# A change to a kernel

A Trainium2 kernel in raw Bass. Each change is traced through the code before it is run; then its result is given, and at the end why.

## The inputs

From the reference program:

~~~python
D_MODEL = 1024
BATCH = 1
SEQ = 256
DEPTH = 1
HEAD_DIM = 64
ROT_DIM = HEAD_DIM // 4
ROPE_THETA = 500000.0
NORM_EPS = 1e-6
NEG_INF = -1e30
BIG = 1e30
A_HEADS = 8
A_BLOCK = 256
A_TOPK = 3
A_QBLOCK = 64
B_HEADS = 8
B_KV_HEADS = 2
B_GROUP = B_HEADS // B_KV_HEADS
CMP_LEN = 32
CMP_STRIDE = 16
CMP_HIDDEN = 256
SLC_BLOCK = 64
SLC_TOPN = 16
WINDOW = 512
B_QBLOCK = 64
PEER_HEADS = 8
PEER_NKEYS = 128
PEER_N = PEER_NKEYS * PEER_NKEYS
PEER_QDIM = 256
PEER_HALF = PEER_QDIM // 2
PEER_TOPK = 16
PEER_CHUNK = 128
A_WIDTH = A_HEADS * HEAD_DIM
B_WIDTH = B_HEADS * HEAD_DIM
B_KV_WIDTH = B_KV_HEADS * HEAD_DIM
N_BRANCH = 2
IN_COLS = 3 * A_WIDTH + B_WIDTH + 6 * B_KV_WIDTH + 3 * B_HEADS + N_BRANCH * D_MODEL
DEPTH_2 = 2
N_MIXERS = 2
N_ATTN_LAYERS = (DEPTH_2 + 1) // 2
N_POOL_LAYERS = DEPTH_2 // 2
GRID_W = 64
EPS = 1e-6
N_HEADS = D_MODEL // HEAD_DIM
N_KV_HEADS = 4
GQA_GROUP = N_HEADS // N_KV_HEADS
Q_BLOCK = 128
ROPE_THETA_2 = 10000.0
ROPE_PAIRS = HEAD_DIM // 4
def setup_inputs(seed=0):
    out = dict(first_inputs(seed))
    for name, value in second_inputs(seed + 1).items():
        if name != "x":
            out[name + "_2"] = value
    return out
def setup_inputs(seed=0):
    import zlib
    import numpy as np
    out = dict(_drawn_inputs(seed))
    spreads = {}
    factors = {'b_merge': 2.994,
     'a_q_g': 4.592,
     'a_k_g': 3.921,
     'b_q_g': 3.898,
     'b_kc_g': 6.066,
     'b_ks_g': 5.519,
     'b_kw_g': 5.397,
     'cmp_pos_k': 4.72,
     'cmp_k_b1': 8.0,
     'cmp_k_b2': 8.0,
     'cmp_v_b1': 5.614,
     'cmp_v_b2': 3.386,
     'attn_norm_2': 4.946,
     'attn_q_gain_2': 8.0,
     'attn_k_gain_2': 7.574,
     'xattn_norm_2': 7.773,
     'mem_norm_2': 5.405,
     'ffn_conv_b_2': 3.004}
    for name, (base, spread) in spreads.items():
        noise = np.random.default_rng([zlib.crc32(name.encode()), seed]).standard_normal(out[name].shape)
        drawn = base * np.exp(spread * noise) if base else spread * noise
        out[name] = __import__('jax').numpy.asarray(drawn.astype(out[name].dtype))
    for name, factor in factors.items():
        out[name] = (out[name] * factor).astype(out[name].dtype)
    return out
~~~

## The kernel

This version passes the check below. Parts that the changes do not touch are left out, as marked.

~~~python
from contextlib import ExitStack
import numpy as np
import concourse.bass as bass
from concourse import mybir
F32 = mybir.dt.float32
F32R = mybir.dt.float32r
U32 = mybir.dt.uint32
BF16 = mybir.dt.bfloat16
ALU = mybir.AluOpType
ACT = mybir.ActivationFunctionType
AXX = mybir.AxisListType.X
P = 128
S = 256
T = S // P
D = 1024
KD = D // P
HD = 64
# ... lines 18 to 29 left out
PEER_HEADS, NKEYS, TOPK = 8, 128, 16
# ... lines 31 to 37 left out
GRID_W = 64
UNIT_COLS = 1024
ROT = 16
RAW = 8
NSPLIT = 4
# ... lines 43 to 64 left out
UNIT = {name: n for n, name in enumerate(UNITS)}
CHOICE = UNIT[("xk", 0, 0)]
# ... lines 67 to 69 left out
FIRST2 = UNIT[("xk", 1, 0)]
PRELOAD = 96
# ... lines 72 to 81 stand in the diff
GATES_BEHIND = {("scores", 0): (0, 3), ("scores", 1): (3, 4), ("turns", 1): (4, 5), ("scores", 3): (5, 6), ("turns", 3): (6, 7),
# ... lines 83 to 86 left out
def bank_groups():
# ... lines 88 to 100 left out
    out += [(("pq", g), "a") for g in range(3)]
# ... lines 102 to 107 stand in the diff
    for i in range(DEPTH2):
# ... lines 109 to 119 left out
GROUPS = bank_groups()
GROUP = {name: q for q, (name, _) in enumerate(GROUPS)}
RING = 4
def freed(q):
    who = GROUPS[q][1]
    return who, sum(1 for _, w in GROUPS[:q + 1] if w == who)
FILLED = {"attn": 0, "ffn0": 1, "x1": 3}
NORMS = ["norm1", "mem", "norm2", "attn", "x0", "ffn0", "pool", "x1", "ffn1", "final"]
TURNS = ["norm1", "mem0", "norm2", "mem1", "attn", "x0", "ffn0", "x1", "ffn1"]
GAINS_OF = TURNS + ["pool"]
BY_FACTORS = ("norm1", "norm2", "ffn1")
FIRST_TURN = {0: (0, 0), 1: (1, 0), 2: (2, 0), 6: (2, 1), 3: (3, 0), 7: (3, 1), 4: (6, 0), 5: (7, 0)}
FIRST_SIGNALS = {0: 1, 1: 2, 2: 3, 6: 3, 3: 4, 7: 4, 4: 5, 5: 6}
IN_HALVES = 2
SPREAD = ("norm2", "ffn1")
# ... lines 135 to 139 left out
    def __init__(self, at=0):
        self.at = at
# ... lines 142 to 145 left out
IDENT, EPSC, GAINS, IOTA = SM.take(P), SM.take(1), SM.take(len(GAINS_OF) * KD), SM.take(NKEYS)
# ... lines 147 to 154 left out
def block_stack(nc: bass.Bass, x, mem, weights, expert_u, expert_v, small, layer1, band, wide_gains, out):
    with ExitStack() as ctx:
        def sb(name, shape, dt=F32):
            return ctx.enter_context(nc.sbuf_tensor(name, shape, dt))
        def sem(name):
            return ctx.enter_context(nc.semaphore(name))
# ... lines 161 to 163 left out
        HT_room = sb("HT", [P, 2 * KD * S + 128], F32R)
        wsplit = sb("wsplit", [P, NSPLIT, 2, UNIT_COLS], F32R)
        root_table = stat[:, 10:11]
# ... lines 167 to 172 stand in the diff
            at = HT_BEGINS.get(name, 0)
            return HT_room[:, at:at + 2 * KD * S].rearrange("p (b k s) -> p b k s", b=2, k=KD)
        HT = HT_at("norm1")
        ident = smalls[:, IDENT]
        iota = smalls[:, IOTA]
# ... lines 178 to 183 left out
        def tensor(scope, name, *dims, dt=F32):
            return scope.enter_context(nc.sbuf_tensor(name, [P, *dims], dt))
        def area(t, cols, *dims, dt=None):
            v = t[:, cols.take(int(np.prod(dims)))]
            if dt is not None:
                v = v.bitcast(dt)
            names = " ".join(f"d{i}" for i in range(len(dims)))
            sizes = {f"d{i}": d for i, d in enumerate(dims)}
            return v.rearrange(f"p ({names}) -> p {names}", **sizes) if len(dims) > 1 else v
        def f32(ap):
            return ap.bitcast(F32)
# ... lines 195 to 217 left out
        c.at = 20 * S
        rtmp1 = area(attn1, c, 2, T, 8, ROT)
        c.at = 20 * S
# ... lines 221 to 225 left out
        c.at = 20 * S + 2048
# ... lines 227 to 259 left out
        pick = tensor(choice, "pick", 16 * S + T * PEER_HEADS * 2 * NKEYS + 6500)
# ... lines 261 to 263 left out
        srep = area(pick, c, 2, NKEYS)
# ... lines 265 to 268 left out
        tv = area(pick, c, T, PEER_HEADS, TOPK)
        ti = area(pick, c, T, PEER_HEADS, TOPK, dt=U32)
        tab = area(pick, c, 2, T * PEER_HEADS * TOPK, dt=U32)
        ptab = area(pick, c, 4 * T * PEER_HEADS * TOPK // 2, dt=BF16).rearrange("p (a t k h) -> p a t k h", a=4, t=T, k=TOPK)
        at16 = area(pick, c, T * PEER_HEADS * TOPK, dt=BF16).rearrange("p (s n) -> p s n", s=2)
# ... lines 274 to 295 stand in the diff
        H2 = tensor(second, "H2", T, D)
        inner = ExitStack()
# ... lines 298 to 333 left out
            return head_block(n, NORMED, projq, sq1, hstat1)
# ... lines 335 to 342 stand in the diff
                return raw0[:, slot, :] if slot < 4 else raw1a[:, slot - 4, :]
            return raw1b[:, slot, :] if slot < 4 else raw0[:, slot - 4, :]
# ... lines 345 to 347 left out
        w_landed = [sem(f"w_landed{s}") for s in range(RAW)]
        w_hi, w_freed = sem("w_hi_made"), sem("w_freed")
        w_lo_up0 = sem("w_lo_of_first_up_by_pool")
        w_lo_key1 = sem("w_lo_of_second_key_by_pool")
        w_lo_out, w_lo_cmp = sem("w_lo_out_by_vector"), sem("w_lo_odd_of_compression_by_vector")
# ... lines 353 to 365 stand in the diff
        bank_full = sem("bank_full")
        bank_freed = {"a": sem("bank_freed_by_scalar"), "d": sem("bank_freed_by_vector")}
        norm_half = sem("norm_half")
        warm_made, first_turned = sem("warm_tile_made"), sem("first_turned")
        half_hi, half_lo = sem("first_half_of_unit_hi"), sem("first_half_of_unit_lo")
        norm_sq, norm_root, norm_h, norm_t = sem("norm_sq"), sem("norm_root"), sem("norm_h"), sem("norm_t")
        norm_a, norm_d = sem("norm_hi_by_scalar"), sem("norm_lo_by_vector")
# ... lines 373 to 381 left out
        last_gate_full, cmp_value = sem("last_gate_full"), sem("cmp_value")
# ... lines 383 to 388 stand in the diff
        a_w, a_v = sem("a_weighted"), sem("a_times_v")
# ... lines 390 to 395 left out
        def bank(name):
            return PS[4 + GROUP[name] % RING]
        def wait_full(eng, name):
            eng.wait_ge(bank_full, sum(1 for n, _ in GROUPS[:GROUP[name] + 1] if n[0] not in ("ya", "yb", "y2", "pt2", "yx", "xvb", "held", "mt") and n != ("mg", 7)))
        def wait_freed(eng, name):
            who, count = freed(GROUP[name])
            if who == "x":
                eng.wait_ge(xvb_out[name[1]], 1)
            elif who == "n":
                eng.wait_ge(norm_d, KD * TURNS.index("mem0") + 2 * (name[1] + 1))
            elif who == "m":
                eng.wait_ge(last_gate_made, 4)
            elif who == "t":
                eng.wait_ge(t_out, JOBS["self"] + 2 * (name[1] + 1))
            else:
                eng.wait_ge(bank_freed[who], count)
# ... lines 412 to 415 left out
        def lo_made(u):
# ... lines 417 to 433 left out
            return w_lo_even, u // 2 + 1 - (1 if u > UP0 else 0) - (0 if u < CHOICE else (FIRST2 - CHOICE) // 2)
        def wait_expert_slot(eng, u):
            if u - FIRST2 < 3:
# ... lines 437 to 449 stand in the diff
                "win": lambda: ("win", at[0], 3), "qkv": lambda: ("qkv", at[0], 3), "xv1": lambda: ("xv1", at[0], 3), "mg": lambda: ("mg", 2 * at[0] + 1),
# ... lines 451 to 456 left out
        def units_of_turn(name):
            first = {"norm1": ("win", 0, 0), "norm2": ("wq", 0), "attn": ("qkv", 0, 0), "x": ("xq",), "ffn": ("ffu",)}
            key = first.get(name) or first.get(name[:-1])
# ... lines 460 to 462 left out
        def turned_chunk(name, c):
            b, half = (c % 4, c // 4) if name in SPREAD else (c // 2, c % 2)
# ... lines 465 to 467 left out
        def first_chunk(c):
            b, half = FIRST_TURN[c]
# ... lines 470 to 473 left out
        def tok(t):
            return slice(t * P, (t + 1) * P)
# ... lines 476 to 552 left out
        def _(sp):
            def load(n, u):
                sp.dma_start(sb_raw(u), weights[n]).then_inc(w_landed[u % RAW], 16)
            def load_turns(n0, n1):
                with sp.Fori(n0 // RAW, n1 // RAW) as i:
                    for s in range(RAW):
                        made, count = lo_made(n0 + s - RAW)
                        sp.wait_ge(made, i * (RAW // 2) + (count - n0 // 2))
                        load(i * RAW + s, n0 + s)
            def load_units(u0, u1):
# ... lines 563 to 576 stand in the diff
                load(u, u)
            sp.dma_start(smalls[:, SMALL1:], small[:, SMALL1:]).then_inc(in_more, 16)
# ... lines 579 to 639 stand in the diff
                    sp.dma_start(X2[:, n - 4, :], park[0][:, (n - 4) * D:(n - 3) * D]).then_inc(in_x2, 16)
                elif n < 10:
# ... lines 642 to 648 stand in the diff
            for t in range(T):
                sp.wait_ge(v_parked[t], 16)
            load_units(n, n + RAW)
            sp.dma_start(kv_in[:, :, :], park[1:3].rearrange("w p d -> p w d")).then_inc(in_kv, 16)
# ... lines 653 to 655 left out
            sp.wait_ge(k_parked, 32)
# ... lines 657 to 667 left out
        def _(pe):
            state = {"frees": 0}
            def mm(out, lhsT, rhs, start, stop, **kw):
                ins = pe.matmul(out, lhsT, rhs, start=start, stop=stop, **kw)
                if state["frees"]:
                    ins.then_inc(w_freed, 1)
                    state["frees"] = 0
                return ins
# ... lines 676 to 690 left out
            def tiles_of(w, **sizes):
                return lambda part: w(part).rearrange("p (k n) -> p k n", **sizes)
            def open_bank(name):
                q = GROUP[name]
                if q >= RING:
                    wait_freed(pe, GROUPS[q - RING][0])
                return PS[4 + q % RING]
# ... lines 698 to 1133 left out
            for m in range(8):
# ... lines 1135 to 1144 left out
                elif hp < 3:
# ... lines 1146 to 1148 left out
                    ins.then_inc(bank_full, 1)
                if t == 1:
                    feature_groups(("pq",), ("wq",), queries_behind(hp), HT)
            feature_tile(open_bank(("xk", 0, 0))[:, S:2 * S], ("xk", 0, 1), memT).then_inc(bank_full, 1)
            feature_groups(("xk", 0), ("xk", 0), range(1, 4), memT)
            wide("xv0", ("xv", 0), memT, KD, lambda k: None)
            turn_by_banks(memN, lambda n: pe.wait_ge(wide_out, 4 * WIDE.index("xv0") + n + 1))
# ... lines 1156 to 1179 stand in the diff
                        ins = mm3(PS[4 + 2 * t + h][:, :], lambda a: wexp[:, s % 2, a, tok(t)],
                                  lambda b: wsplit[:, s, b, h * 512:(h + 1) * 512], start, stop, skip_group_check=True)
                        if stop:
                            ins.then_inc(wide_done, 1)
# ... lines 1184 to 1202 stand in the diff
                    open_bank(("xk", 1, g))
                b = bank(("xk", 1, g))
# ... lines 1205 to 1208 left out
                if c == 1:
                    ins.then_inc(bank_full, 1)
            pe.wait_ge(wide_out, 4 * WIDE.index("peer") + GROUP["xk", 1, 0] % RING + 1)
# ... lines 1212 to 1284 left out
        def _(pool):
            def lo_turn(i, n0, slots):
                for s in slots:
                    pool.wait_ge(w_hi, i * RAW + (s + 1))
# ... lines 1289 to 1295 stand in the diff
                for w in range(2):
# ... lines 1297 to 1303 left out
            for u in range(UP0, UP2):
                pool.wait_ge(w_hi, u + 1)
                pool.tensor_tensor(wsplit[:, u % NSPLIT, 1, :], sb_raw(u), f32(wsplit[:, u % NSPLIT, 0, :]),
# ... lines 1307 to 1330 stand in the diff
                               f32(wsplit[:, (FIRST2 + 1) % NSPLIT, 0, :]), ALU.subtract).then_inc(lo_made(FIRST2 + 1)[0], 1)
        @block.scalar
        def _(act):
            split, limit, halves = [0], [FIRST2], [0]
            def split_to(u1):
                for u in range(split[0], min(u1, limit[0])):
                    act.wait_ge(w_landed[u % RAW], 16 * (u // RAW + 1))
# ... lines 1338 to 1405 left out
            def copy_bank(name, dst, width=512, rows=P, scale=1.0):
                full(name)
                src = bank(name)[0:rows, 0:width]
                if len(dst.shape) == 3:
                    src = src.rearrange("p (a b) -> p a b", a=dst.shape[1])
                act.activation(dst, src, ACT.Copy, scale=scale).then_inc(bank_freed["a"], 1)
# ... lines 1412 to 1576 left out
            act.activation(kout[:, 1, :], bank(("xk", 0, 0))[:, S:2 * S], ACT.Copy).then_inc(bank_freed["a"], 1)
            for g in range(1, 4):
                copy_bank(("xk", 0, g), kout[:, 2 * g:2 * g + 2, :])
# ... lines 1580 to 1641 stand in the diff
            split_to(FIRST2 + 4)
# ... lines 1643 to 1645 left out
            act.dma_start(park[3][:, 0:512], kout2[:, 0:2, :].rearrange("p k s -> p (k s)")).then_inc(k_parked, 16)
# ... lines 1647 to 1724 left out
        def _(dve):
# ... lines 1726 to 1736 left out
            def link(ins):
                ins.then_inc(chain, 1)
                links[0] += 1
                dve.wait_ge(chain, links[0])
# ... lines 1741 to 1792 left out
            def copy_bank(name, dst, src):
                full(name)
                dve.tensor_copy(dst, src).then_inc(bank_freed["d"], 1)
# ... lines 1796 to 2110 left out
            def by_rank(ap):
                return ap.rearrange("p t h k -> p t k h")
# ... lines 2113 to 2134 left out
            def pick():
# ... lines 2136 to 2146 left out
                for s in range(2):
                    half = slice(s * T * P, (s + 1) * T * P)
# ... lines 2149 to 2151 left out
            def top16(values, spare, v, ix):
                link(dve.max(v[:, 0:8], values))
                dve.max_index(ix[:, 0:8], v[:, 0:8], values)
                link(dve.match_replace(spare, v[:, 0:8], values, LOW))
# ... lines 2156 to 2164 stand in the diff
                for h in range(2 * (m // 2), 2 * (m // 2) + 2):
# ... lines 2166 to 2179 left out
            dve.tensor_tensor(tv[:, :, :, :], tv[:, :, :, :], gsum[:, 0, :, :].unsqueeze(3).to_broadcast([P, T, 8, TOPK]),
                              ALU.subtract).then_inc(gate_less, 1)
            norm_out("mem1", memT)
            pick_positions()
            pick()
# ... lines 2185 to 2243 stand in the diff
            for t in range(T):
                for h in range(2):
                    wait_wide_done(dve, "peer", t, h)
                    o = X2[:, t, h * 512:(h + 1) * 512]
                    dve.tensor_tensor(o, o, PS[4 + 2 * t + h][:, :], ALU.add).then_inc(wide_out, 1)
# ... lines 2249 to 2287 left out
                            dve.tensor_tensor(o, o, bank(("py", t, g2))[:, :], ALU.add).then_inc(pool_done, 1)
# ... lines 2289 to 2350 left out
    at = np.cumsum([0, 512, 512, 512, 512, 128, 128, 128, 128, 128, 128, 24])
# ... lines 2352 to 2393 left out
    row, col = np.floor(pos / GRID_W).astype(np.float32), (pos % GRID_W).astype(np.float32)
    ang = np.stack([row[:, None] * inv, col[:, None] * inv], axis=1)
    rope2 = np.stack([np.cos(ang), np.sin(ang)]).reshape(2, T, P, 2, 16).transpose(2, 0, 1, 3, 4)
    tokens = np.arange(S)
# ... lines 2398 to 2451 left out
        args.append(nc.dram_tensor(name, v.shape, F32, kind="ExternalInput").ap())
# ... lines 2453 to 2456 left out
~~~

## The check

Each version is built for the chip and then run in the instruction-level simulator with its race detector on. The run must end, and the outputs must be finite and agree with the reference within bounds. A version can fail by a data race, a semaphore race, a deadlock, NaN or inf, wrong values, a read of memory that it has not written, or a refusal by the build. The simulator fills memory that was never written with NaN and refuses most reads of bytes that still belong to an earlier tile.

## Change 1, to the kernel above

~~~diff
--- before.py
+++ after.py
@@ -72,10 +72,10 @@
 ALONE, ALONE_END = FIRST2, len(UNITS)
 EARLY = 12
 BULK = NKEYS - EARLY
-SHIFT = 16
-ZEROED = 16
-ZERO_BEHIND = {53: 11, 64: 1, 68: 1, 72: 1, 76: 1, 80: 1}
-ROWS = NKEYS * NKEYS * S
+KEPT = 4
+TOGETHER = 4
+HOT_GROUPS = S // TOGETHER
+FIRST_HOT, HOT_SPAN = 2, 112
 QK_ORDER = (0, 4, 1, 5, 2, 3, 6)
 CMP_ROWS = B_HEADS * N_CMP
 TURNED_SLOTS = {"ab": 4, "self": 2}
@@ -102,6 +102,7 @@
     for hp in range(4):
         out += [(("sc", m), "a") for m in (2 * hp, 2 * hp + 1)] + [(("pq", g), "a") for g in queries_behind(hp)]
     out += [(("xk", 0, g), "a") for g in range(4)] + [(("ua", e), "a") for e in range(EARLY)]
+    out += [(("et", m), "aad"[m]) for m in range(3)]
     out += [(("xk", 1, 0), "a")]
     out += [(("qkv", n, t), "da"[t]) for n in range(3) for t in range(T)]
     out += [(("xv1", 0, t), "a") for t in range(T)]
@@ -167,6 +168,9 @@
         ropeg = sb("ropeg", [P, 2, 4, T, 2, 16])
         act_e = sb("act_e", [P, 2, S])
         wexp = sb("wexp", [P, 2, 2, S], F32R)
+        under_raw0 = ExitStack()
+        hot_a = under_raw0.enter_context(nc.sbuf_tensor("hot_a", [P, 2, TOGETHER, NKEYS], F32R))
+        under_raw0.close()
         raw0 = sb("raw0", [P, 4, UNIT_COLS])
         PS = [ctx.enter_context(nc.psum_tensor(f"bank{b}", [P, 512], F32)) for b in range(8)]
         def HT_at(name):
@@ -274,22 +278,38 @@
         i16b = area(pick, c, TOPK * T * PEER_HEADS, dt=BF16).rearrange("p (j s t h) -> p j s t h", j=TOPK, s=2, t=T)
         onehot16 = pq[:, :, :].rearrange("p a t -> p (a t)").bitcast(BF16).rearrange("p (j n) -> p j n", j=TOPK)
         ex = area(pick, c, 2, T, TOPK * PEER_HEADS)
+        tvk = area(pick, c, T, TOPK, PEER_HEADS)
         gsum = area(pick, c, 2, T, PEER_HEADS)
-        tokens_of = area(pick, c, T)
-        assert c.at <= pick.shape[1], (c.at, pick.shape)
         memT_flat = f32(memT[:, :, :, :]).rearrange("p a k s -> p a (k s)")
         choice.close()
         first.close()
         run = ExitStack()
-        acts = tensor(run, "acts", NKEYS, S)
+        gates = tensor(run, "gates", NKEYS, S)
         run.close()
+        eT_parts = wexp[:, :, :, :].rearrange("p a b t -> p (a b) t")
+        eT = f32(eT_parts)
+        hot_b = wsplit[:, 0, :, :].rearrange("p r (t b n) -> p r t b n", t=TOGETHER, b=2)
+        iota_bank, ones_bank = PS[2][:, 0:NKEYS], PS[3][:, :].rearrange("p (t n) -> p t n", t=TOGETHER)
+        diagonal, warm_tile = act_e[:, 0, 0:P], act_e[:, 1, 0:P]
         ropeg_flat = ropeg[:, :, :, :, :, :].rearrange("p a b c d e -> p (a b c d e)")
-        row_of, gate_of = ropeg_flat[:, 0:T * P].bitcast(U32), ropeg_flat[:, T * P:2 * T * P]
-        first_gate_rows = [f32(wexp[:, 1, n, :]) for n in range(2)]
-        gate_rows = [f32(HT_room[:, n * S:(n + 1) * S]) for n in range(4)]
-        diagonal, warm_tile, zeros = act_e[:, 0, 0:P], act_e[:, 1, 0:P], act_e[:, 1, :]
-        def block_of(n):
-            return (n + SHIFT) % NKEYS
+        a_slots = [act_e[:, 0, :], act_e[:, 1, :], ropeg_flat[:, 0:S], ropeg_flat[:, S:2 * S]]
+        a_rows = [f32(HT_room[:, n * S:(n + 1) * S]) for n in range(4)]
+        def hot_block(g):
+            return FIRST_HOT + g * HOT_SPAN // HOT_GROUPS
+        def hot_groups_at(m):
+            return [g for g in range(HOT_GROUPS) if hot_block(g) == m]
+        def hot_banks(g):
+            return [PS[4 + (2 * g + n) % 4] for n in range(2)]
+        def u_slot(n):
+            return n % 3 + 1
+        def u_raw(n):
+            return sb_raw(n) if n < RAW else raw0[:, u_slot(n), :]
+        def u_landed(n):
+            return (first_landed[n], 16) if n < RAW else (landed[u_slot(n)], 16 * ((n - RAW) // 3 + 1))
+        def v_block(e):
+            return (e + NKEYS - KEPT) % NKEYS
+        def v_landed(e):
+            return landed[e % 4], 16 * (e // 4 + 1 + sum(1 for n in range(RAW, NKEYS) if u_slot(n) == e % 4))
         second = ctx.enter_context(ExitStack())
         raw1b = tensor(second, "raw1b", 4, UNIT_COLS)
         X2 = tensor(second, "X2", T, D)
@@ -335,8 +355,7 @@
         def head_block2(n):
             return head_block(n, (N_HEADS + N_KV) * HD, qkv, sq2, hstat2)
         park = nc.dram_tensor("parked", (7, P, 2048), F32).ap()
-        gate_table = nc.dram_tensor("gate_table", (ROWS, 1), F32).ap()
-        gate_blocks = gate_table.rearrange("(i p t) o -> i p (t o)", p=P, t=S)
+        a_park = nc.dram_tensor("acts_parked", (NKEYS, P, S), F32).ap()
         def sb_raw(u):
             slot = u % RAW
             if u < FIRST2:
@@ -353,13 +372,11 @@
         w_lo_alone, ropeg_made = sem("w_lo_odd_by_vector"), sem("rope_gains_made")
         w_lo_win, ropeg1_made, qcol_made = sem("w_lo_win_by_vector"), sem("rope_gains_of_layer1"), sem("query_gains_made")
         w_lo_even, w_lo_odd, w_lo_choice = sem("w_lo_by_vector"), sem("w_lo_by_pool"), sem("w_lo_even_by_pool")
-        early_landed = [sem(f"early_landed{n}") for n in range(RAW)]
+        first_landed = [sem(f"first_u_landed{n}") for n in range(RAW)]
         landed = [sem(f"expert_landed{s}") for s in range(4)]
-        g_landed = [sem(f"gates_landed{s}") for s in range(4)]
-        e_hi = sem("expert_hi_made")
-        u_lo_first, u_lo = sem("first_u_lo_by_pool"), sem("u_lo_by_vector")
-        v_lo_even, v_lo_odd = sem("v_lo_even_by_vector"), sem("v_lo_odd_by_pool")
-        zeroed, scattered = sem("table_zeroed"), sem("gates_scattered")
+        a_landed = [sem(f"acts_landed{s}") for s in range(4)]
+        e_hi, u_lo, v_lo = sem("expert_hi_made"), sem("u_lo_by_pool"), sem("v_lo_by_vector")
+        a_parked = sem("acts_parked_again")
         x_parked, k_parked, v_parked = sem("x_parked"), sem("k_parked"), [sem(f"v_parked{t}") for t in range(T)]
         m_parked, in_memT = sem("memT_parked"), sem("in_memT")
         in_k1, in_memk, pool_scaled = sem("in_k1"), sem("in_memk"), sem("pool_scaled")
@@ -383,6 +400,8 @@
         xvb_full, xvb_out = sem("memory_values_full"), [sem("memory_values_out_by_scalar"), sem("memory_values_out_by_vector")]
         t_full, t_out, y_full = sem("probsT_full"), sem("probsT_out"), sem("y_full")
         gate_less, gate_exp, ex_done = sem("gate_less"), sem("gate_exp"), sem("experts_done")
+        et_hi, iota_made, ones_made = sem("gates_hi_by_scalar"), sem("iota_in_bank"), sem("ones_made")
+        hot_made, hot_full, hot_out = sem("hot_made"), sem("hot_full"), sem("hot_out")
         a_full, a_lo = sem("a_full"), sem("a_low_half_copied")
         a_sum, a_gelu = sem("a_halves_added"), sem("a_gelu")
         a_mul, a_hi = sem("a_times_gates"), sem("a_hi_made")
@@ -437,13 +456,6 @@
                 eng.wait_ge(a_v, NKEYS - 3 + u - FIRST2)
             else:
                 wait_wide_done(eng, "peer", T - 1, 1)
-        def u_lo_made(n):
-            return (u_lo_first, n + 1) if n < EARLY else (u_lo, n - EARLY + 1)
-        def v_lo_made(e):
-            return (v_lo_odd if e % 2 else v_lo_even), e // 2 + 1
-        def wait_first_units_used(eng):
-            for u in (CHOICE - 2, FIRST2 - 2, FIRST2 - 1):
-                eng.wait_ge(*lo_made(u))
         def units_to(name):
             kind, at = name[0], name[1:]
             last = {
@@ -563,14 +575,6 @@
                 for u in range(u0, u1):
                     sp.wait_ge(*lo_made(u - RAW))
                     load(u, u)
-                    clear(ZERO_BEHIND.get(u, 0))
-            cleared = [0]
-            def clear(n):
-                rows = ROWS // ZEROED
-                for c in range(cleared[0], cleared[0] + n):
-                    part = gate_table[c * rows:(c + 1) * rows, :].rearrange("(i p t) o -> p i (t o)", p=P, t=S)
-                    sp.dma_start(part, zeros.unsqueeze(1).to_broadcast([P, NKEYS // ZEROED, S])).then_inc(zeroed, 16)
-                cleared[0] += n
             for t in range(T):
                 sp.dma_start(X1[:, t, :], x[0, tok(t), :]).then_inc(in_x[t], 16)
             for u in range(4):
@@ -579,61 +583,63 @@
             sp.dma_start(consts1, layer1).then_inc(in_layer1, 16)
             for u in range(4, RAW):
                 load(u, u)
-            sp.wait_ge(warm_made, 1)
-            load_units(RAW, FIRST2)
+            load_units(RAW, CHOICE + RAW)
+            load_turns(CHOICE + RAW, FIRST2)
             for n in range(RAW):
                 sp.wait_ge(*lo_made(FIRST2 - RAW + n))
-                sp.dma_start(sb_raw(n), expert_u[block_of(n)]).then_inc(early_landed[n], 16)
+                sp.dma_start(sb_raw(n), expert_u[n]).then_inc(first_landed[n], 16)
             for t in range(T):
                 sp.wait_ge(wide_out, 4 * WIDE.index("xv0") + 2 * (t + 1))
                 sp.dma_start(park[2][:, t * D:(t + 1) * D], Hp[:, t, :]).then_inc(v_parked[t], 16)
             sp.wait_ge(norm_d, KD * (TURNS.index("mem1") + 1))
             sp.dma_start(park[5:7].rearrange("w p d -> p w d"), memT_flat).then_inc(m_parked, 16)
-            def load_u(n, s, b):
-                sp.dma_start(raw0[:, s, :], expert_u[b]).then_inc(landed[s], 16)
-            def load_v(e, s):
-                sp.dma_start(raw0[:, s, :], expert_v[e]).then_inc(landed[s], 16)
-            def load_gates(e, s):
-                rows = first_gate_rows[e] if isinstance(e, int) and e < 2 else gate_rows[s]
-                sp.dma_start(rows, gate_blocks[e]).then_inc(g_landed[s], 16)
-            for n in range(RAW, EARLY + 4):
-                sp.wait_ge(*u_lo_made(n - 4 if n >= RAW + 4 else n - RAW))
-                load_u(n, n % 4, block_of(n))
-            with sp.Fori(EARLY // 4 + 1, (NKEYS - SHIFT) // 4) as i:
+            def park_a(n):
+                if n < EARLY:
+                    sp.wait_ge(bank_freed["a"], freed(GROUP["ua", n])[1])
+                else:
+                    sp.wait_ge(a_gelu, n - EARLY + 1)
+                sp.dma_start(a_park[n], a_slots[n % 4]).then_inc(a_parked, 16)
+            for n in range(RAW, NKEYS):
+                sp.wait_ge(u_lo, n - 2 if n >= RAW + 3 else (n // 3 * 3 + (0, 0, 1)[n % 3]) - (5 if n == RAW else 8) + 1)
+                sp.dma_start(raw0[:, u_slot(n), :], expert_u[n]).then_inc(landed[u_slot(n)], 16)
+                if n >= 6:
+                    park_a(n - 6)
+            def load_v(e, s, b):
+                sp.dma_start(raw0[:, s, :], expert_v[b]).then_inc(landed[s], 16)
+            def load_a(s, b):
+                sp.dma_start(a_rows[s], a_park[b]).then_inc(a_landed[s], 16)
+            for e in range(4):
+                if e == 0:
+                    sp.wait_ge(hot_full, HOT_GROUPS)
+                else:
+                    sp.wait_ge(u_lo, (0, NKEYS - 1, NKEYS, NKEYS - 2)[e])
+                load_v(e, e, v_block(e))
+                if e < 2:
+                    park_a(NKEYS - 6 + e)
+            sp.wait_ge(a_full, BULK)
+            sp.wait_ge(a_parked, 16 * (NKEYS - KEPT))
+            for e in range(4, 8):
+                sp.wait_ge(v_lo, e - 3)
+                load_v(e, e % 4, v_block(e))
+                load_a(e % 4, v_block(e))
+            def expert_inputs(e, s):
+                sp.wait_ge(v_lo, e - 3)
+                load_v(e, s, v_block(e))
+                sp.wait_ge(a_mul, e - 3)
+                load_a(s, v_block(e))
+            with sp.Fori(2, PRELOAD // 4) as i:
                 for s in range(4):
-                    sp.wait_ge(u_lo, i * 4 + (s - 4 - EARLY + 1))
-                    load_u(i * 4 + s, s, i * 4 + (s + SHIFT))
-            for n in range(NKEYS - SHIFT, NKEYS):
-                sp.wait_ge(*u_lo_made(n - 4))
-                load_u(n, n % 4, block_of(n))
-            for e in range(4):
-                sp.wait_ge(*u_lo_made(NKEYS - 4 + e))
-                load_v(e, e)
-                if e == 1:
-                    sp.wait_ge(scattered, 16 * T * P)
-                    load_gates(0, 0)
-                    load_gates(1, 1)
-            sp.wait_ge(a_full, BULK)
-            for e in range(2, 4):
-                load_gates(e, e)
-            def expert_inputs(e, s):
-                sp.wait_ge(*v_lo_made(e - 4))
-                load_v(e, s)
-                sp.wait_ge(a_mul, e - 3)
-                load_gates(e, s)
-            with sp.Fori(1, PRELOAD // 4) as i:
-                for s in range(4):
-                    sp.wait_ge(v_lo_odd if s % 2 else v_lo_even, i * 2 + (s // 2 - 1))
-                    load_v(i * 4 + s, s)
+                    sp.wait_ge(v_lo, i * 4 + (s - 3))
+                    load_v(i * 4 + s, s, i * 4 + (s - KEPT))
                     sp.wait_ge(a_mul, i * 4 + (s - 3))
-                    load_gates(i * 4 + s, s)
+                    load_a(s, i * 4 + (s - KEPT))
             sp.wait_ge(x_parked, 16)
             sp.wait_ge(m_parked, 16)
             for n in range((NKEYS - PRELOAD) // 2):
                 for e in range(PRELOAD + 2 * n, PRELOAD + 2 * n + 2):
                     expert_inputs(e, e % 4)
                 if n == 0:
-                    sp.wait_ge(a_mul, PRELOAD - 4)
+                    sp.wait_ge(a_mul, PRELOAD - 8)
                 if n < 4:
                     load(FIRST2 + n, FIRST2 + n)
                 elif n < 6:
@@ -642,7 +648,7 @@
                     sp.dma_start(memT2_flat[:, (n - 6) * 1024:(n - 5) * 1024],
                                  park[5 + (n - 6) // 2][:, (n - 6) % 2 * 1024:(n - 6) % 2 * 1024 + 1024]).then_inc(in_memT, 16)
             for s in range(4):
-                sp.wait_ge(*v_lo_made(NKEYS - 4 + s))
+                sp.wait_ge(v_lo, NKEYS - 3 + s)
                 load(FIRST2 + 4 + s, FIRST2 + 4 + s)
             n = FIRST2 + RAW
             sp.wait_ge(k_parked, 16)
@@ -1156,24 +1162,40 @@
             state["frees"] = True
             for n in range(EARLY):
                 b = open_bank(("ua", n))
-                pe.wait_ge(*u_lo_made(n))
-                w = tiles_of(lambda part: wsplit[:, n % 4, part, :], k=KD)
+                pe.wait_ge(u_lo, n + 1)
+                w = tiles_of(lambda part: wsplit[:, u_slot(n), part, :], k=KD)
                 for k in range(KD):
                     ins = mm3(b[:, 0:S], lambda a: w(a)[:, k, :], lambda c: HT[:, c, k, :], k == 0, k == KD - 1)
                 ins.then_inc(bank_full, 1)
-            def times_u(m, s):
-                pe.wait_ge(u_lo, m + 1)
-                if not isinstance(m, int) or m >= 2:
+            pe.wait_ge(ex_done, 1)
+            for m in range(3):
+                b = open_bank(("et", m))
+                for t in range(T):
+                    src = ex[:, m, t, :] if m < 2 else tvk[:, t, :, :].rearrange("p k h -> p (k h)")
+                    ins = pe.transpose(b[:, tok(t)], src, ident)
+                ins.then_inc(bank_full, 1)
+            def times_u(m):
+                pe.wait_ge(u_lo, m + EARLY + 1)
+                if m >= 2:
                     pe.wait_ge(a_sum, m - 1)
-                w = tiles_of(lambda part: wsplit[:, s, part, :], k=KD)
-                by_hi, by_lo = PS[s % 2][:, 0:S], PS[s % 2][:, :].rearrange("p (b n) -> p b n", b=2)
+                w = tiles_of(lambda part: wsplit[:, u_slot(m + EARLY), part, :], k=KD)
+                by_hi, by_lo = PS[m % 2][:, 0:S], PS[m % 2][:, :].rearrange("p (b n) -> p b n", b=2)
                 for k in range(KD):
                     mm(by_lo, w(0)[:, k, :], HT[:, :, k, :], k == 0, k == KD - 1, skip_group_check=True)
                 for k in range(KD):
                     ins = mm(by_hi, w(1)[:, k, :], HT[:, 0, k, :], False, k == KD - 1, skip_group_check=True)
                 ins.then_inc(a_full, 1)
-            def times_v(e, s, lo, start=False, stop=False):
-                pe.wait_ge(*lo)
+            def gate_products(g):
+                pe.wait_ge(hot_made, g + 1)
+                if g >= 2:
+                    pe.wait_ge(hot_out, 2 * (g - 1))
+                for j in range(TOGETHER):
+                    half = slice(j % 2 * 2 * NKEYS, (j % 2 + 1) * 2 * NKEYS)
+                    ins = mm(hot_banks(g)[j // 2][:, half], hot_a[:, g % 2, j, :],
+                             hot_b[:, g % 2, j, :, :].rearrange("p b n -> p (b n)"), True, True)
+                ins.then_inc(hot_full, 1)
+            def times_v(e, s, start=False, stop=False):
+                pe.wait_ge(v_lo, e + 1)
                 pe.wait_ge(a_w, e + 1)
                 for t in range(T):
                     for h in range(2):
@@ -1184,19 +1206,21 @@
                 if not stop:
                     ins.then_inc(a_v, 1)
             pe.wait_ge(norm_d, KD * (TURNS.index("mem1") + 1))
-            for m in range(4):
-                times_u(m, m)
-            with pe.Fori(1, BULK // 4) as i:
-                for s in range(4):
-                    times_u(i * 4 + s, s)
-            wait_freed(pe, ("ua", EARLY - 1))
+            for m in range(BULK):
+                for g in hot_groups_at(m):
+                    if g == 0:
+                        for n in range(3):
+                            wait_freed(pe, ("et", n))
+                    gate_products(g)
+                times_u(m)
+            pe.wait_ge(hot_out, 2 * HOT_GROUPS)
             for e in range(4):
-                times_v(e, e, v_lo_made(e), start=e == 0)
+                times_v(e, e, start=e == 0)
             with pe.Fori(1, NKEYS // 4 - 1) as i:
                 for s in range(4):
-                    times_v(i * 4 + s, s, (v_lo_odd if s % 2 else v_lo_even, i * 2 + (s // 2 + 1)))
+                    times_v(i * 4 + s, s)
             for e in range(NKEYS - 4, NKEYS):
-                times_v(e, e % 4, v_lo_made(e), stop=e == NKEYS - 1)
+                times_v(e, e % 4, stop=e == NKEYS - 1)
             pe.wait_ge(in_memT, 64)
             def mem_key(g, c):
                 if c == 0:
@@ -1289,7 +1313,7 @@
                     pool.tensor_tensor(wsplit[:, s % NSPLIT, 1, :], sb_raw(n0 + s), f32(wsplit[:, s % NSPLIT, 0, :]),
                                        ALU.subtract).then_inc(lo_made(n0 + s)[0], 1)
             odd = range(1, RAW, 2)
-            pool.memset(zeros, 0.0).then_inc(warm_made, 1)
+            pool.memset(warm_tile, 0.0).then_inc(warm_made, 1)
             pool.wait_ge(in_more, 16)
             for n in range(5):
                 gain = smalls[:, HG1][:, n * ROT:(n + 1) * ROT].rearrange("p (x j) -> p x j", x=2)
@@ -1307,24 +1331,9 @@
                                    ALU.subtract).then_inc(lo_made(u)[0], 1)
             with pool.Fori(CHOICE // RAW, FIRST2 // RAW) as i:
                 lo_turn(i, CHOICE, range(RAW))
-            for n in range(EARLY):
+            for n in range(NKEYS):
                 pool.wait_ge(e_hi, n + 1)
-                src = sb_raw(n) if n < RAW else raw0[:, n % 4, :]
-                pool.tensor_tensor(wsplit[:, n % 4, 1, :], src, f32(wsplit[:, n % 4, 0, :]), ALU.subtract).then_inc(u_lo_first, 1)
-            pool.wait_ge(zeroed, 16 * ZEROED)
-            pool.wait_ge(ex_done, 1)
-            for h in range(PEER_HEADS):
-                if h:
-                    pool.wait_ge(scattered, 16 * T * TOPK * h)
-                for t in range(T):
-                    for k in range(TOPK):
-                        n = t * P + k * PEER_HEADS + h
-                        pool.indirect_dma_start(gate_table, bass.IndirectOffsetOnAxis(row_of[:, n:n + 1], 0), gate_of[:, n:n + 1],
-                                                None, compute_op=ALU.add).then_inc(scattered, 16)
-            with pool.Fori(0, NKEYS // 4) as i:
-                for s in (1, 3):
-                    pool.wait_ge(e_hi, i * 4 + (NKEYS + s + 1))
-                    pool.tensor_tensor(wsplit[:, s, 1, :], raw0[:, s, :], f32(wsplit[:, s, 0, :]), ALU.subtract).then_inc(v_lo_odd, 1)
+                pool.tensor_tensor(wsplit[:, u_slot(n), 1, :], u_raw(n), f32(wsplit[:, u_slot(n), 0, :]), ALU.subtract).then_inc(u_lo, 1)
             pool.wait_ge(w_hi, FIRST2 + 2)
             pool.wait_ge(*lo_made(FIRST2))
             pool.tensor_tensor(wsplit[:, (FIRST2 + 1) % NSPLIT, 1, :], sb_raw(FIRST2 + 1),
@@ -1580,62 +1589,71 @@
             wait_freed(act, ("xk", 0, 3))
             act.dma_start(park[1], kout[:, :, :].rearrange("p k s -> p (k s)")).then_inc(k_parked, 16)
             split_to(FIRST2)
-            def first_part(s, turn, src=None):
+            def first_part(s, turn, src):
                 act.wait_ge(*turn)
-                act.activation(wsplit[:, s, 0, :], raw0[:, s, :] if src is None else src, ACT.Copy).then_inc(e_hi, 1)
+                act.activation(wsplit[:, s, 0, :], src, ACT.Copy).then_inc(e_hi, 1)
             def first_part_of_u(n):
-                if n < 4:
-                    act.wait_ge(w_freed, FIRST2 - NSPLIT + n + 1)
+                if n < 3:
+                    act.wait_ge(w_freed, FIRST2 - 2 + n)
+                elif n < EARLY + 3:
+                    wait_full(act, ("ua", n - 3))
                 else:
-                    wait_full(act, ("ua", n - 4))
-                if n < RAW:
-                    first_part(n % 4, (early_landed[n], 16), sb_raw(n))
+                    act.wait_ge(a_full, n - 3 - EARLY + 1)
+                first_part(u_slot(n), u_landed(n), u_raw(n))
+            def first_part_of_v(e):
+                if e == 0:
+                    act.wait_ge(hot_full, HOT_GROUPS)
+                elif e < 4:
+                    act.wait_ge(a_full, (0, BULK - 1, BULK, BULK - 2)[e])
                 else:
-                    first_part(n % 4, (landed[n % 4], 16 * (n // 4 - 1)))
-            for n in range(3):
+                    act.wait_ge(a_v, e - 3)
+                first_part(e % 4, v_landed(e), raw0[:, e % 4, :])
+            for n in range(2):
                 first_part_of_u(n)
             for t in range(T):
                 for h in range(2):
                     wait_wide_done(act, "xv0", t, h)
                     act.activation(Hp[:, t, h * 512:(h + 1) * 512], PS[2 * t + h][:, :], ACT.Copy).then_inc(wide_out, 1)
             norm_out("mem1", memT)
-            act.wait_ge(x_parked, 16)
+            first_part_of_u(2)
+            def wait_a_slot(n):
+                if n >= 4:
+                    act.wait_ge(a_parked, 16 * (n - 3))
             for n in range(EARLY):
-                if n == RAW:
-                    for t in range(T):
-                        act.wait_ge(v_parked[t], 16)
+                wait_full(act, ("ua", n))
+                wait_a_slot(n)
+                act.activation(a_slots[n % 4], bank(("ua", n))[:, 0:S], ACT.Gelu_apprx_tanh).then_inc(bank_freed["a"], 1)
                 first_part_of_u(n + 3)
-                wait_full(act, ("ua", n))
-                act.activation(acts[:, block_of(n), :], bank(("ua", n))[:, 0:S], ACT.Gelu_apprx_tanh).then_inc(bank_freed["a"], 1)
+                if n == 8:
+                    act.wait_ge(norm_d, KD * (TURNS.index("mem1") + 1))
+                    act.activation(iota_bank, iota, ACT.Copy).then_inc(iota_made, 1)
                 if n == 5:
                     act.wait_ge(gate_less, 1)
                     act.activation(tv[:, :, :, :], tv[:, :, :, :], ACT.Exp).then_inc(gate_exp, 1)
-            act.wait_ge(k_parked, 16)
-            act.wait_ge(m_parked, 16)
-            act.wait_ge(zeroed, 16 * ZEROED)
-            act.wait_ge(ex_done, 1)
-            def u_step(i, s, shift):
-                act.wait_ge(a_full, i * 4 + (s + 1))
-                act.activation(act_e[:, s % 2, :], PS[s % 2][:, S:2 * S], ACT.Copy).then_inc(a_lo, 1)
-                first_part((s + 3) % 4, (landed[(s + 3) % 4], i * 16 + 16 * ((EARLY + s + 3) // 4 - 1)))
-                act.wait_ge(a_sum, i * 4 + (s + 1))
-                act.activation(acts[:, bass.ds(i * 4 + (EARLY + s + shift), 1), :], act_e[:, s % 2, :].unsqueeze(1),
-                               ACT.Gelu_apprx_tanh).then_inc(a_gelu, 1)
-            wraps = (NKEYS - SHIFT - EARLY) // 4
-            with act.Fori(0, wraps) as i:
-                for s in range(4):
-                    u_step(i, s, SHIFT)
-            with act.Fori(wraps, BULK // 4) as i:
-                for s in range(4):
-                    u_step(i, s, SHIFT - NKEYS)
-            for j in range(3, 8):
-                if j >= 4:
-                    act.wait_ge(a_v, j - 3)
-                first_part(j % 4, (landed[j % 4], 16 * ((NKEYS + j) // 4 - 1)))
+            for m in range(2):
+                copy_bank(("et", m), eT_parts[:, m, :], S)
+            wait_full(act, ("et", 2))
+            act.activation(eT_parts[:, 2, :], bank(("et", 2))[:, 0:S], ACT.Copy).then_inc(et_hi, 1)
+            for m in range(BULK):
+                n = EARLY + m
+                a = a_slots[n % 4]
+                wait_a_slot(n)
+                act.wait_ge(a_full, m + 1)
+                act.activation(a, PS[m % 2][:, S:2 * S], ACT.Copy).then_inc(a_lo, 1)
+                if n + 3 < NKEYS:
+                    first_part_of_u(n + 3)
+                else:
+                    first_part_of_v(n + 3 - NKEYS)
+                act.wait_ge(a_sum, m + 1)
+                act.activation(a, a, ACT.Gelu_apprx_tanh).then_inc(a_gelu, 1)
+            for e in range(3, 8):
+                first_part_of_v(e)
+            before = v_landed(8)[1] - 2 * 16
+            assert all(v_landed(e)[1] == 16 * (e // 4) + (before if e % 4 == 0 else v_landed(e % 4)[1]) for e in range(8, NKEYS))
             with act.Fori(2, NKEYS // 4) as i:
                 for s in range(4):
                     act.wait_ge(a_v, i * 4 + (s - 3))
-                    first_part(s, (landed[s], i * 16 + 16 * (NKEYS // 4 - 1)))
+                    first_part(s, (landed[s], i * 16 + v_landed(s)[1]), raw0[:, s, :])
             limit[0] = len(UNITS)
             split_to(FIRST2 + 3)
             norm_sums_by_halves("attn", X2, H2, after_wide("peer"))
@@ -2156,9 +2174,6 @@
                 link(dve.max(v[:, 8:16], spare))
                 return dve.max_index(ix[:, 8:16], v[:, 8:16], spare)
             split_to(CHOICE)
-            link(dve.tensor_tensor(srep[:, 0, :], ident, iota, ALU.mult))
-            link(dve.tensor_reduce(tokens_of[:, 0:1], srep[:, 0, :], AXX, ALU.add))
-            link(dve.tensor_scalar(tokens_of[:, 1:2], tokens_of[:, 0:1], float(P), None, ALU.add))
             for m in range(8):
                 wait_freed(dve, ("sc", m))
                 t = m % 2
@@ -2185,59 +2200,84 @@
             dve.wait_ge(gate_exp, 1)
             link(dve.tensor_reduce(gsum[:, 0, :, :], tv[:, :, :, :], AXX, ALU.add))
             link(dve.reciprocal(gsum[:, 1, :, :], gsum[:, 0, :, :]))
-            link(dve.tensor_tensor(gate_of.rearrange("p (t k h) -> p t k h", t=T, k=TOPK), by_rank(tv[:, :, :, :]),
-                                   gsum[:, 1, :, :].unsqueeze(2).to_broadcast([P, T, TOPK, PEER_HEADS]), ALU.mult))
-            expert, key2 = (ex[:, m].rearrange("p t n -> p (t n)") for m in (1, 0))
-            link(dve.scalar_tensor_tensor(out=expert, in0=expert, scalar=float(NKEYS), in1=key2, op0=ALU.mult, op1=ALU.add))
+            dve.tensor_tensor(tvk[:, :, :, :], by_rank(tv[:, :, :, :]),
+                              gsum[:, 1, :, :].unsqueeze(2).to_broadcast([P, T, TOPK, PEER_HEADS]), ALU.mult).then_inc(ex_done, 1)
+            dve.wait_ge(et_hi, 1)
+            dve.tensor_tensor(eT_parts[:, 3, :], bank(("et", 2))[:, 0:S], eT[:, 2, :], ALU.subtract).then_inc(bank_freed["d"], 1)
+            for m in range(3):
+                wait_freed(dve, ("et", m))
+            dve.wait_ge(iota_made, 1)
+            dve.wait_ge(u_lo, RAW)
+            dve.wait_ge(x_parked, 16)
+            dve.wait_ge(k_parked, 16)
+            dve.wait_ge(m_parked, 16)
             for t in range(T):
-                ins = dve.tensor_scalar(row_of[:, tok(t)], ex[:, 1, t, :], float(S), tokens_of[:, t:t + 1], ALU.mult, ALU.add)
-            ins.then_inc(ex_done, 1)
-            def second_part(s, turn, made):
-                dve.wait_ge(e_hi, turn)
-                dve.tensor_tensor(wsplit[:, s, 1, :], raw0[:, s, :], f32(wsplit[:, s, 0, :]), ALU.subtract).then_inc(made, 1)
-            def add_halves(m, s):
+                dve.wait_ge(v_parked[t], 16)
+            def second_part(s, e):
+                dve.wait_ge(e_hi, e + (NKEYS + 1))
+                dve.tensor_tensor(wsplit[:, s, 1, :], raw0[:, s, :], f32(wsplit[:, s, 0, :]), ALU.subtract).then_inc(v_lo, 1)
+            def add_halves(m):
+                a = a_slots[(EARLY + m) % 4]
                 dve.wait_ge(a_lo, m + 1)
-                dve.tensor_tensor(act_e[:, s % 2, :], PS[s % 2][:, 0:S], act_e[:, s % 2, :], ALU.add).then_inc(a_sum, 1)
-            def weigh(e, s, turn):
-                dve.wait_ge(g_landed[s], turn)
-                if isinstance(e, int) and e < 2:
-                    dve.wait_ge(a_gelu, BULK - 1 + e)
-                a = acts[:, bass.ds(e, 1), :] if not isinstance(e, int) else acts[:, e:e + 1, :]
-                g = first_gate_rows[e] if isinstance(e, int) and e < 2 else gate_rows[s]
-                w = act_e[:, s % 2, :]
-                dve.tensor_tensor(w.unsqueeze(1), a, g.unsqueeze(1), ALU.mult).then_inc(a_mul, 1)
+                dve.tensor_tensor(a, PS[m % 2][:, 0:S], a, ALU.add).then_inc(a_sum, 1)
+            def make_hots(g):
+                tokens = slice(TOGETHER * g, TOGETHER * (g + 1))
+                all_keys = iota_bank.unsqueeze(1).to_broadcast([P, TOGETHER, NKEYS])
+                key = lambda row: eT[:, row, tokens].unsqueeze(2).to_broadcast([P, TOGETHER, NKEYS])
+                dve.tensor_tensor(ones_bank, all_keys, key(1), ALU.is_equal).then_inc(ones_made, 1)
+                if g >= 2:
+                    dve.wait_ge(hot_full, g - 1)
+                dve.tensor_tensor(hot_a[:, g % 2, :, :], all_keys, key(0), ALU.is_equal)
+                dve.wait_ge(ones_made, g + 1)
+                dve.tensor_tensor(hot_b[:, g % 2, :, :, :], ones_bank.unsqueeze(2).to_broadcast([P, TOGETHER, 2, NKEYS]),
+                                  eT[:, 2:4, tokens].rearrange("p b t -> p t b").unsqueeze(3).to_broadcast([P, TOGETHER, 2, NKEYS]),
+                                  ALU.mult).then_inc(hot_made, 1)
+            def gates_out(g):
+                dve.wait_ge(hot_full, g + 1)
+                for n, b in enumerate(hot_banks(g)):
+                    at = TOGETHER * g + 2 * n
+                    dve.tensor_reduce(gates[:, :, at:at + 2].rearrange("p i t -> p t i"),
+                                      b[:, :].rearrange("p (t b n) -> p t n b", t=2, b=2), AXX, ALU.add).then_inc(hot_out, 1)
+            def weigh(e, s, b, turn=0):
+                if isinstance(e, int) and e < KEPT:
+                    a = w = a_slots[e]
+                    dve.wait_ge(a_gelu, BULK - KEPT + e + 1)
+                else:
+                    a, w = a_rows[s], act_e[:, s % 2, :]
+                    dve.wait_ge(a_landed[s], turn)
+                g = gates[:, bass.ds(b, 1), :] if not isinstance(b, int) else gates[:, b:b + 1, :]
+                dve.tensor_tensor(w.unsqueeze(1), a.unsqueeze(1), g, ALU.mult).then_inc(a_mul, 1)
                 if not isinstance(e, int) or e >= 2:
                     dve.wait_ge(a_v, e - 1)
                 dve.wait_ge(a_mul, e + 1)
                 dve.tensor_copy(wexp[:, s % 2, 0, :], w).then_inc(a_hi, 1)
                 dve.wait_ge(a_hi, e + 1)
                 dve.tensor_tensor(wexp[:, s % 2, 1, :], w, f32(wexp[:, s % 2, 0, :]), ALU.subtract).then_inc(a_w, 1)
-            for n in range(EARLY, EARLY + 3):
-                second_part(n % 4, n + 1, u_lo)
-            with dve.Fori(0, BULK // 4 - 1) as i:
-                for s in range(4):
-                    add_halves(i * 4 + s, s)
-                    second_part((s + 3) % 4, i * 4 + (EARLY + s + 4), u_lo)
-            for m in range(BULK - 4, BULK):
-                if m == BULK - 1:
-                    weigh(0, 0, 16)
-                add_halves(m, m % 4)
-                if m == BULK - 4:
-                    second_part(3, NKEYS, u_lo)
-                elif m != BULK - 2:
-                    e = m - (BULK - 3)
-                    second_part(e, NKEYS + e + 1, v_lo_even)
-            for e in range(1, 8):
-                weigh(e, e % 4, 16 * (e // 4 + 1))
-                if e % 2:
-                    second_part((e + 3) % 4, NKEYS + e + 4, v_lo_even)
+            for m in range(BULK):
+                for g in hot_groups_at(m):
+                    gates_out(g)
+                add_halves(m)
+                for g in hot_groups_at(m + FIRST_HOT):
+                    make_hots(g)
+                if m == BULK - 3:
+                    dve.wait_ge(hot_out, 2 * HOT_GROUPS)
+                    second_part(0, 0)
+                    weigh(0, 0, v_block(0))
+                if m == BULK - 2:
+                    weigh(1, 1, v_block(1))
+                    second_part(1, 1)
+            second_part(2, 2)
+            for e in range(2, 8):
+                weigh(e, e % 4, v_block(e), 16 * (e // 4))
+                second_part((e + 1) % 4, e + 1)
             with dve.Fori(2, NKEYS // 4 - 1) as i:
                 for s in range(4):
-                    weigh(i * 4 + s, s, i * 16 + 16)
-                    if s % 2:
-                        second_part((s + 3) % 4, i * 4 + (NKEYS + s + 4), v_lo_even)
+                    weigh(i * 4 + s, s, i * 4 + (s - KEPT), i * 16)
+                    second_part((s + 1) % 4, i * 4 + (s + 1))
             for e in range(NKEYS - 4, NKEYS):
-                weigh(e, e % 4, 16 * (e // 4 + 1))
+                weigh(e, e % 4, v_block(e), 16 * (e // 4))
+                if e + 1 < NKEYS:
+                    second_part((e + 1) % 4, e + 1)
             split[0], limit[0] = FIRST2, len(UNITS)
             split_to(FIRST2 + 1)
             dve.wait_ge(in_x2, 32)
~~~

### Trace

1. Hunks in order.
- Constants: SHIFT, ZEROED and ROWS go; KEPT=4, TOGETHER=4, HOT_GROUPS=64 and the hot schedule come.
- `bank_groups`: three "et" groups after "ua".
- Buffers: `hot_a` shares the place of raw0; `tvk` replaces `tokens_of`, and the size assert goes; `gates` takes the place of `acts`; `hot_b` is wsplit slot 0; `a_slots`, `a_rows`, PS[2] and PS[3] get new uses; `u_slot`, `u_raw` and `v_block` are new.
- DRAM: `a_park` replaces `gate_table`.
- Semaphores: `first_landed`, `a_landed`, `u_lo`, `v_lo`, `a_parked`, `hot_*`, `et_hi`, `iota_made`, `ones_made`.
- SP: u loads into raw0 slots 1 to 3, activations parked, v and a loads.
- PE: gate transposes and products. Pool: all second parts of u. Scalar: gelu into `a_slots`. Vector: one-hot tables, gate reductions, second parts of v.

2. Space. `gates` has the size of `acts`. `hot_a` is 2·4·128·4 = 4096 bytes, exactly raw0 slot 0. `tvk` adds 2·16·8 = 256 columns to `pick`. Its total rests on omitted lines, so no sum is formed.

3. Operands. `hot_b` is [2, 4, 2, 128] = 2048 values, all of wsplit slot 0, which u units in slots 1 to 3 avoid. Each gate product has 128 stationary columns and 256 moving columns and fills half a bank. Does the second start=True in a bank harm the first half? By the Trainium skill's PSUM page it clears bits and not data, and no half accumulates later. The data survives.

4. First u units. SP loads units 0 to 7 through `sb_raw(n)`: units 0 to 3 in raw0 slots 0 to 3, units 4 to 7 in raw1a. Scalar and Pool read them through `u_raw(n)`. Unit 3 therefore sits in `raw0[:, 3, :]`.

5. Reuse of raw0. The load of unit n goes to `raw0[:, u_slot(n), :]` with `return n % 3 + 1`. For n=8, 9, 10 the slots are 3, 1, 2, whose previous units are 3, 1, 2. Safe waits on `u_lo` are 4, 2, 3.
The printed expression gives:
- n=8: (6+1) − 5 + 1 = 3.
- n=9: 9 − 8 + 1 = 2.
- n=10: 9 − 8 + 1 = 2, covered by the 3 already met at n=8.
- n=11: n − 2 = 9, which covers unit 8 in slot 3.
- n=64: 62, covering unit 61; n=127: 125, covering unit 124. Both are right.
Only n=8 is short by one.

6. Does another wait cover unit 3 before load 8? `u_lo` reaching 3 means that Pool finished units 0 to 2. Scalar reads unit 3 in `first_part_of_u(n + 3)` at n=0, after `wait_full(act, ("ua", 0))`. Pool reads it after e_hi ≥ 4. SP's other waits between the first eight loads and load 8 are `wide_out` for xv0 and `norm_d` for mem1. Scalar does its parts of both before first_part_of_u(2), hence before unit 3. The Vector lines printed before its mem1 norm wait on nothing after unit 3; the inside of `norm_out` is left out. No printed line orders SP's write of slot 3 behind Scalar's and Pool's reads. If SP is late because Vector finishes mem1 late, the reads may precede the write in time, but the required count is still 3. This is an unordered DMA write against engine reads.

7. Parks. The loop is `for n in range(RAW, NKEYS):` with `if n >= 6: park_a(n - 6)`. RAW is 8, so its first trip parks unit 2; n=9 parks 3; n=127 parks 121. Then e=0 and e=1 park 122 and 123. Does anything park 0 and 1? No printed line does. There are 120 + 2 = 122 parks, and `a_parked` ends at 1952.

8. Waits on that count. Scalar at n needs 16·(n−3): n=4 needs 16, n=64 needs 976, n=125 needs 1952, n=126 needs 1968. SP itself waits for 16·124 = 1984 before the v loop. Check of the earlier trips: at n=64, 61 parks are needed, i.e. units 2 to 62. Park 62 follows load 68, whose wait is u_lo ≥ 66; `first_part_of_u(65)` came after gelu 62. So the run moves on until n=126 and stops there for ever. SP's own 1984 cannot be met either. Rows 0 and 1 of `a_park` are never written, yet v_block(4)=0 and v_block(5)=1 would be loaded; the hang comes before that.

9. Shared count. Parks 2 and 3 can both be in flight when Scalar waits for 16 at n=4, since gelu 3 is already done. The DMA page warns that two transfers sharing a semaphore can fill one threshold together. This is a possible semaphore race, a little later than load 8.

10. Remaining places. Vector writes `hot_a` after `u_lo` ≥ 8, so unit 0 in raw0 slot 0 is already read. `load_v` for e=0 overwrites that place after hot_full = 64, with all its readers done. PS[2] gets iota on Scalar after its wait for `norm_d` of mem1, and Vector waits on `iota_made`. `v_landed(0)` is 16, as no u unit uses landed[0]; slot 3 counts its 40 u loads (8, 11, up to 125) first. These agree.

11. Weighing. Two faults stand in the printed lines: load 8 overwrites raw0 slot 3 with a wait one short, and `a_parked` tops out at 122 parks where 124 are awaited. The hang is certain, but comes near the end of the u phase. The missing order at load 8 also holds on every schedule and is met at the first reuse of raw0, with the shared park count just behind it. The forecast is a data race on raw0 slot 3, with the hang as the next candidate should the detector accept SP's late arrival.

Verdict before the run: it fails with a data race (chance of passing: 3 in 100).

### Result

The version failed with a data race.

~~~text
RaceCondition: Single-core race (core 0)
WRITE(raw0) without proper synchronization with prior op READ(raw0) which is Activation instruction #316, but this WRITE is only synchronized with Activation instructions through #314. The current op is SDMA packets on HWDGE queue of SP (qSPDynamicHW) engines 0,1,2,3,4,5,6,7,8,9,10,11,12,13,14,15 (#111 on engine 0).
Prior Instruction I-12219 : ACT Activation wait:S[first_u_landed3]>=16 out=[dt.float32r@wsplit_set+2048:[[8192, 128], [1, 1024]]] in=[dt.float32@raw0_set+3072:[[4096, 128], [1, 1024]], 0, 1, 0] func=ActivationFunctionType.Copy  update:S[expert_hi_made]++1
Current Instruction I-304 :  SP DMACopy wait:S[u_lo_by_pool]>=3 out=[dt.float32@raw0_set+3072:[[4096, 128], [1, 1024]]] in=[dt.float32@expert_u_set+1048576:[[1024, 128], [1, 1024]]] queue=qSPDynamicHW mode=Copy oob_is_err=True cce_op=AluOpType.bypass single_packet=False ant_dge_precooked=True  update:S[expert_landed3]+=16
~~~

## Trying a fix

Steps 5 and 6 found it: load 8 writes slot 3 behind `u_lo` ≥ 3, though unit 3, Activation #316, needs 4. The repair supplies 4 for loads 8 to 10. It also cures step 7's missing parks 0 and 1, and step 9's shared count by a semaphore per slot.

~~~diff
--- before.py
+++ after.py
@@ -377,5 +377,5 @@
         a_landed = [sem(f"acts_landed{s}") for s in range(4)]
         e_hi, u_lo, v_lo = sem("expert_hi_made"), sem("u_lo_by_pool"), sem("v_lo_by_vector")
-        a_parked = sem("acts_parked_again")
+        a_parked = [sem(f"acts_parked_again{s}") for s in range(4)]
         x_parked, k_parked, v_parked = sem("x_parked"), sem("k_parked"), [sem(f"v_parked{t}") for t in range(T)]
         m_parked, in_memT = sem("memT_parked"), sem("in_memT")
@@ -599,10 +599,10 @@
                 else:
                     sp.wait_ge(a_gelu, n - EARLY + 1)
-                sp.dma_start(a_park[n], a_slots[n % 4]).then_inc(a_parked, 16)
-            for n in range(RAW, NKEYS):
-                sp.wait_ge(u_lo, n - 2 if n >= RAW + 3 else (n // 3 * 3 + (0, 0, 1)[n % 3]) - (5 if n == RAW else 8) + 1)
-                sp.dma_start(raw0[:, u_slot(n), :], expert_u[n]).then_inc(landed[u_slot(n)], 16)
-                if n >= 6:
-                    park_a(n - 6)
+                sp.dma_start(a_park[n], a_slots[n % 4]).then_inc(a_parked[n % 4], 16)
+            for n in range(6, NKEYS):
+                if n >= RAW:
+                    sp.wait_ge(u_lo, n - 2 if n >= RAW + 3 else 4)
+                    sp.dma_start(raw0[:, u_slot(n), :], expert_u[n]).then_inc(landed[u_slot(n)], 16)
+                park_a(n - 6)
             def load_v(e, s, b):
                 sp.dma_start(raw0[:, s, :], expert_v[b]).then_inc(landed[s], 16)
@@ -618,5 +618,6 @@
                     park_a(NKEYS - 6 + e)
             sp.wait_ge(a_full, BULK)
-            sp.wait_ge(a_parked, 16 * (NKEYS - KEPT))
+            for s in range(4):
+                sp.wait_ge(a_parked[s], 16 * ((NKEYS - KEPT) // 4))
             for e in range(4, 8):
                 sp.wait_ge(v_lo, e - 3)
@@ -1619,5 +1620,5 @@
             def wait_a_slot(n):
                 if n >= 4:
-                    act.wait_ge(a_parked, 16 * (n - 3))
+                    act.wait_ge(a_parked[n % 4], 16 * (n // 4))
             for n in range(EARLY):
                 wait_full(act, ("ua", n))
~~~

`u_lo` ≥ 4 puts both reads of unit 3 before load 8. Parks 0 to 123 give 31 per slot, so Scalar's last wait and SP's wait both ask for 496, and each park follows Scalar's previous wait on its semaphore. Parks 0 and 1 need only units already loaded. Three more semaphores must fit. The later gate and weighing phases have not run yet, and bank numbers in left-out lines shift by three groups, which is the main risk. Chance of passing: 66 in 100.

The patched version failed with a data race.

~~~text
RaceCondition: Single-core race (core 0)
WRITE(bank3) without proper synchronization with prior op READ(bank3) which is DVE instruction #669, but this WRITE is only synchronized with DVE instructions through #667.
Prior Instruction I-15654 : DVE TensorTensor wait:S[ones_made]>=1 out=[dt.float32r@wsplit_set:[[8192, 128], [1, 1024]]] in=[dt.float32@bank3_set:[[512, 128], [128, 4], [0, 2], [1, 128]], dt.float32@wexp_set+512:[[1024, 128], [1, 4], [256, 2], [0, 128]]] op=AluOpType.mult  update:S[hot_made]++1
Current Instruction I-15657 : DVE TensorTensor out=[dt.float32@bank3_set:[[512, 128], [1, 512]]] in=[dt.float32@bank2_set:[[512, 128], [0, 4], [1, 128]], dt.float32@wexp_set+260:[[1024, 128], [1, 4], [0, 128]]] op=AluOpType.is_equal  update:S[ones_made]++1
~~~

### A second try, on top of the first

The raw0 fault is gone and the run reaches the gate tables, where a fault it hid now shows. The prior instruction, DVE #669, is the product of `make_hots(0)`: it reads all of `ones_bank`, bank3, and raises `hot_made` to 1. The current one is the first line of `make_hots(1)`, which overwrites bank3. It carries no wait, and the message has Vector synchronized only through #667. `ones_made` ≥ 1 orders the first table before its product, but nothing orders the product before the second table: the wait on `hot_full` stands later and only from g=2. Change 1 added this single buffer. A repair has to wait for product g−1, which is `hot_made` ≥ g, before table g is written. The hot tables have two buffers and `hot_full`; the weighing steps already wait for their own last operations.

~~~diff
--- before.py
+++ after.py
@@ -2226,4 +2226,6 @@
                 all_keys = iota_bank.unsqueeze(1).to_broadcast([P, TOGETHER, NKEYS])
                 key = lambda row: eT[:, row, tokens].unsqueeze(2).to_broadcast([P, TOGETHER, NKEYS])
+                if g:
+                    dve.wait_ge(hot_made, g)
                 dve.tensor_tensor(ones_bank, all_keys, key(1), ALU.is_equal).then_inc(ones_made, 1)
                 if g >= 2:
~~~

Before table g, `hot_made` has been raised exactly g times, each by an earlier Vector product, so the wait can always be met and covers the read of bank3. It adds no cross-engine cycle, space or semaphore. Gate products, reductions, parked rows and the second layer's shifted banks have still not run to their end. Their printed counts agree, so a further hidden fault, probably in left-out lines, is the remaining risk. Chance of passing: 73 in 100.

The patched version passed the check.

The run confirms both orders: unit 3 is read before load 8, and `hot_made` ≥ g closes the bank3 race. Parking rows 0 and 1 and `a_parked` per slot passed with them, but no run tested either alone. Not run on a chip. Load 8 now also waits for gelu 1; gelu 0 already stands ahead of unit 3's first part in Scalar's program. On "already wait for their own last operations": `weigh` waits on `a_mul` and `a_hi`, and Vector has no printed wait on `a_w` itself.

## Why change 1 failed

The deciding rule, from the code and the message, is that a buffer's refill must be ordered after the last reader of its earlier contents. Before the change, `n % 4` gave both the slot of a first unit in raw0 and that of its refill, and `u_lo_made(n - RAW)` named exactly the unit being replaced. On a chip nothing else printed holds the DMA back either, and a late Scalar would split unit 8's bytes as unit 3; how often is not run.

The second fault falls under the same rule inside one engine: the check counts Vector's own earlier read as ordered only through a semaphore that Vector has waited for or an explicit drain. Before the change no printed line made one-hot tables in PS[3], so nothing there needed such a wait. Whether a chip would let the second table overtake the product's read is not run, so there the second patch may do no more than quiet the check.

The trace in hindsight. Step 5 decided it, and step 6 named Scalar's read of unit 3, the message's pair. No step asked what orders one table in `ones_bank` before the next; step 10 looked at PS[2] alone. Step 11's "Two faults stand in the printed lines" is therefore short: the `ones_bank` race stands there too.

One side remark in step 8 is false: "`first_part_of_u(65)` came after gelu 62". In the bulk loop `first_part_of_u(n + 3)` is issued before that trip's gelu; park 62 still waits for `a_gelu`, so the conclusion stands.

The 122 parks recount (120 + 2), against 124 awaited: the hang is not run. The patched version lacks it, since its loop starts at 6 and parks 0 and 1 before load 8. It also lacks step 9's shared count, with `a_parked[n % 4]`; that race is not run either. Step 6 flagged the left-out inside of `norm_out`; the message settles that doubt.

To carry over. When a buffer ring starts from units placed by one slot map (`sb_raw`) and refills by another (`u_slot`), work out for each first refill which unit last held the slot, and compare the waits met by then, earlier ones on the same queue included, with that unit's last reader. Do the same for a single buffer that one engine both reads and rewrites, such as `ones_bank`.
